# A change to a kernel

A Trainium2 kernel in Tile. Each change is traced through the code before it is run; then its result is given, and at the end why.

## The inputs

From the reference program:

~~~python
D_MODEL = 1024
BATCH = 1
SEQ = 256
DEPTH = 2
CTX_LEN = 256
GRID_W = 64
N_BRANCH = 3
BRANCH_W = 512
MLA_HEADS = 8
MLA_NOPE = 64
MLA_ROPE = 32
MLA_QK = MLA_NOPE + MLA_ROPE
MLA_V = BRANCH_W // MLA_HEADS
MLA_Q_LORA = 256
MLA_KV_LORA = 128
GLA_HEADS = 4
GLA_DK = (D_MODEL // 2) // GLA_HEADS
GLA_DV = BRANCH_W // GLA_HEADS
GLA_GATE_RANK = 16
GLA_GATE_NORMALIZER = 16.0
RET_HEADS = 4
RET_DK = BRANCH_W // RET_HEADS
RET_DV = BRANCH_W // RET_HEADS
D_FF = 2816
CONV_W = 3
CHUNK = 64
Q_BLOCK = 128
ROPE_THETA = 10000.0
RET_THETA = 10000.0
EPS = 1e-6
F32 = jnp.float32
N_IN = sum(width for _, width in IN_LAYOUT)
CTX_SIDE = ('mla_kv', 'mla_kr', 'gla_k', 'gla_v', 'gla_rf', 'gla_rb', 'ret_k', 'ret_v')
QUERY_SIDE = ('mla_q', 'gla_q', 'gla_g', 'ret_q', 'ret_g', 'gate_mla', 'gate_gla', 'gate_ret')
kernel_name = 'hybrid_mla_gla_retention_dit_block'
_drawn_inputs = setup_inputs
def setup_inputs(seed: int = 0) -> dict:
    key = jax.random.key(seed)
    ks = iter(jax.random.split(key, 32))
    def nrm(shape, scale):
        return scale * jax.random.normal(next(ks), shape, F32)
    def gain(shape):
        return 1.0 + nrm(shape, 0.02)
    L, D = DEPTH, D_MODEL
    ret_base = jnp.log(-jnp.log1p(-(2.0 ** (-5.0 - jnp.arange(RET_HEADS, dtype=F32)))))
    return {
        'x': nrm((BATCH, SEQ, D), 1.0),
        'c': nrm((BATCH, D), 1.0),
        'ctx': nrm((BATCH, CTX_LEN, D), 1.0),
        'c_ctx': nrm((D,), 1.0),
        'w_ada': nrm((L, D, 6 * D), 0.5 * D ** -0.5),
        'b_ada': nrm((L, 6 * D), 0.02),
        'norm1_w': gain((L, D)),
        'norm2_w': gain((L, D)),
        'w_in': nrm((L, D, N_IN), D ** -0.5),
        'b_gate': nrm((L, N_BRANCH, D), 0.02),
        'mla_q_norm_a': gain((L, MLA_Q_LORA)),
        'mla_w_qb': nrm((L, MLA_Q_LORA, MLA_HEADS * MLA_QK), MLA_Q_LORA ** -0.5),
        'mla_kv_norm_a': gain((L, MLA_KV_LORA)),
        'mla_w_kvb': nrm((L, MLA_KV_LORA, MLA_HEADS * (MLA_NOPE + MLA_V)), MLA_KV_LORA ** -0.5),
        'mla_q_norm': gain((L, MLA_QK)),
        'mla_k_norm': gain((L, MLA_QK)),
        'gla_w_gk2': nrm((L, 2, GLA_GATE_RANK, GLA_HEADS * GLA_DK), GLA_GATE_RANK ** -0.5),
        'gla_b_gk': nrm((L, 2, GLA_HEADS * GLA_DK), 0.1),
        'gla_o_norm': gain((L, GLA_DV)),
        'ret_decay': ret_base + nrm((L, 2, RET_HEADS), 0.01),
        'w_branch': nrm((L, N_BRANCH, BRANCH_W, D), BRANCH_W ** -0.5),
        'w_out': nrm((L, D, D), D ** -0.5),
        'w_ffn_in': nrm((L, D, 2 * D_FF), D ** -0.5),
        'w_dw': nrm((L, CONV_W, D_FF), CONV_W ** -0.5),
        'b_dw': nrm((L, D_FF), 0.02),
        'w_ffn_out': nrm((L, D_FF, D), D_FF ** -0.5),
    }
def setup_inputs(seed=0):
    import zlib
    import numpy as np
    out = dict(_drawn_inputs(seed))
    spreads = {}
    factors = {'norm1_w': 6.446,
     'norm2_w': 5.993,
     'b_gate': 8.0,
     'mla_q_norm_a': 8.0,
     'mla_kv_norm_a': 8.0,
     'mla_q_norm': 8.0,
     'mla_k_norm': 8.0,
     'gla_b_gk': 7.675,
     'gla_o_norm': 8.0,
     'b_dw': 8.0}
    for name, (base, spread) in spreads.items():
        noise = np.random.default_rng([zlib.crc32(name.encode()), seed]).standard_normal(out[name].shape)
        drawn = base * np.exp(spread * noise) if base else spread * noise
        out[name] = jnp.asarray(drawn.astype(out[name].dtype))
    for name, factor in factors.items():
        out[name] = (out[name] * factor).astype(out[name].dtype)
    return out
~~~

## The kernel

This version passes the check below. Parts that the changes do not touch are left out, as marked.

~~~python
import math
from contextlib import ExitStack
import numpy as np
import concourse.bass as bass
import concourse.tile as tile
from concourse import mybir
from concourse._compat import with_exitstack
F32 = mybir.dt.float32
F32R = mybir.dt.float32r
I32 = mybir.dt.int32
U8 = mybir.dt.uint8
AF = mybir.ActivationFunctionType
ALU = mybir.AluOpType
AX = mybir.AxisListType
D = 1024
KD = 8
L = 2
T = 512
NH_MLA, NOPE, ROPE, QK = 8, 64, 32, 96
NH = 4
DK = 128
CHUNK = 64
DFF = 2816
NFF = DFF // 128
FF_SPLIT = (0, 12, 22)
EPS = 1e-6
ROPE_PERM = list(range(0, 8)) + list(range(16, 24)) + list(range(8, 16)) + list(range(24, 32))
C_MQ, C_MKV, C_MKR = 0, 256, 384
C_GQ, C_GK, C_GV, C_GG = 416, 928, 1440, 1952
C_RF = 2464
C_RQ, C_RK, C_RV, C_RG = 2496, 3008, 3520, 4032
C_GATE = 4544
P_N1, P_N2, P_BG, P_QNA, P_KVNA, P_BGK, P_ON = 0, 8, 16, 40, 42, 43, 51
P_WDW, P_BDW, P_QN, P_KN, P_RD, P_QNR, P_KNR = 52, 118, 140, 141, 142, 150, 182
NPAR = 214
K_ID, K_R, K_COS, K_SIN, K_C32, K_S32 = 0, 128, 640, 1152, 1664, 1728
NCST = 1792
def unit_order():
    u = [("mla", i) for i in range(4)]
    def inputs(k, q, vg, p):
        return ([("b", k, 2 * p + h) for h in range(2)] + [("b", q, 2 * p + h) for h in range(2)]
                + [("vg", vg, p, i) for i in range(4)])
    for p in range(2):
        u += inputs(C_GK, C_GQ, C_GV, p)
    for p in range(2):
        u += inputs(C_RK, C_RQ, C_RV, p)
    for n in range(3):
        for i in range(4):
# ... lines 49 to 55 left out
UNITS = unit_order()
UIDX = {u: i for i, u in enumerate(UNITS)}
NU = len(UNITS)
@with_exitstack
def kernel_body(ctx, tc, wu, wada, bada, hin, cond, cst, msk, par, wqb, wkvb, wgk2, out, dbg=None):
    nc = tc.nc
    PE, ACT, DVE, POOL = nc.tensor, nc.scalar, nc.vector, nc.gpsimd
    PS = bass.MemoryType.PSUM
    cpool = ctx.enter_context(tc.tile_pool(name="cpool", bufs=1))
    wp = ctx.enter_context(tc.tile_pool(name="wp", bufs=3))
    up = ctx.enter_context(tc.tile_pool(name="up", bufs=23))
    s1 = ctx.enter_context(tc.tile_pool(name="s1", bufs=10))
    dp = ctx.enter_context(tc.tile_pool(name="dp", bufs=1, space=bass.MemoryType.DRAM))
    tp = ctx.enter_context(tc.tile_pool(name="tp", bufs=8))
    t2 = ctx.enter_context(tc.tile_pool(name="t2", bufs=10))
    st = ctx.enter_context(tc.tile_pool(name="st", bufs=18))
    pm = ctx.enter_context(tc.tile_pool(name="pm", bufs=4, space=PS))
    pd = ctx.enter_context(tc.tile_pool(name="pd", bufs=4, space=PS))
    cnt = [0]
    def nm(s):
        cnt[0] += 1
        return f"{s}{cnt[0]}"
    def U(shape, dt=F32):
        return up.tile(shape, dt, tag="u", name=nm("u"))
    def TT(shape, dt=F32):
        return tp.tile(shape, dt, tag="t", name=nm("t"))
    def T2(shape, dt=F32):
        return t2.tile(shape, dt, tag="t2", name=nm("s"))
    def S1(shape, dt=F32):
        return s1.tile(shape, dt, tag="s1", name=nm("x"))
    def ST(n, dt=F32):
        return st.tile([128, n], dt, tag="st", name=nm("st"))
    def PM(shape=(128, 512)):
        return pm.tile(list(shape), F32, tag="m", name=nm("pm"))
    def PD(shape=(128, 512)):
        return pd.tile(list(shape), F32, tag="d", name=nm("pd"))
    cs = cpool.tile([128, NCST], F32, name="cs")
    nc.sync.dma_start(out=cs, in_=cst)
    mk = cpool.tile([128, 2, 128], U8, name="mk")
    mkf = T2([128, 2, 128])
    nc.sync.dma_start(out=mkf, in_=msk)
    DVE.tensor_copy(out=mk, in_=mkf)
    pr = [cpool.tile([128, NPAR], F32, name=f"pr{l}") for l in range(L)]
    for l in range(L):
        nc.sync.dma_start(out=pr[l], in_=par[l])
    ident = cs[:, K_ID:K_ID + 128]
    rel = cs[:, K_R:K_R + 512].rearrange("p (j i) -> p j i", j=2)
    cosT = cs[:, K_COS:K_COS + 512]
# ... lines 104 to 106 left out
    resetf = cpool.tile([128, 512], F32, name="resetf")
    POOL.memset(resetf, 1.0)
    POOL.memset(resetf.rearrange("p (c t) -> p c t", t=CHUNK)[:, :, 0:1], 0.0)
    lnc = cpool.tile([128, 1], F32, name="lnc")
    POOL.memset(lnc, -0.5 * math.log(DK))
    def rsqrt(ss, n, scale):
        v, y, t = ST(n), ST(n, I32), ST(n)
        DVE.tensor_scalar(out=v, in0=ss, scalar1=scale, scalar2=EPS, op0=ALU.mult, op1=ALU.add)
        DVE.tensor_scalar(out=y, in0=v.bitcast(I32), scalar1=1, scalar2=None, op0=ALU.logical_shift_right)
        DVE.tensor_scalar(out=y, in0=y, scalar1=-1.0, scalar2=float(0x5F3759DF), op0=ALU.mult, op1=ALU.add)
        yf = y.bitcast(F32)
        r = ST(n)
        for i in range(3):
            DVE.tensor_tensor(out=t, in0=yf, in1=yf, op=ALU.mult)
            DVE.scalar_tensor_tensor(out=t, in0=t, scalar=-0.5, in1=v, op0=ALU.mult, op1=ALU.mult)
            DVE.scalar_tensor_tensor(out=(r if i == 2 else yf), in0=t, scalar=1.5, in1=yf, op0=ALU.add, op1=ALU.mult)
        return r
    def split(hi, lo, src):
        ACT.activation(out=hi, in_=src, func=AF.Copy)
        DVE.tensor_tensor(out=lo, in0=src, in1=hi.bitcast(F32), op=ALU.subtract)
    def mm3(o, lh, ll, rh, rl, start, stop, **kw):
        PE.matmul(o, lh, rh, start=start, stop=False, **kw)
        PE.matmul(o, lh, rl, start=False, stop=False, **kw)
        PE.matmul(o, ll, rh, start=False, stop=stop, **kw)
    def wunit(l, key, n=1024):
        raw = wp.tile([128, 1024], F32, tag="raw", name=nm("raw"))
        nc.sync.dma_start(out=raw[:, :n], in_=wu[l, UIDX[key], :, :n])
        hi = wp.tile([128, 1024], F32R, tag="wh", bufs=3, name=nm("wh"))
        lo = wp.tile([128, 1024], F32R, tag="wl", bufs=3, name=nm("wl"))
        split(hi[:, :n], lo[:, :n], raw[:, :n])
        return hi, lo
    side = []
    bg = []
    def step(q):
        try:
            return next(q[0])
        except StopIteration:
            q.pop(0)
            return 0
    def advance(ns):
        if bg:
            step(bg)
        while side and ns > 0:
            ns -= step(side)
    def finish(g, q):
        while any(x is g for x in q):
            step(q)
    cnd = cpool.tile([128, KD, 32], F32, name="cnd")
    POOL.memset(cnd, 0.0)
    craw = ST(16)
    nc.sync.dma_start(out=craw, in_=cond)
    cth = ST(16)
    ACT.activation(out=cth, in_=craw, func=AF.Tanh, scale=0.5)
    DVE.tensor_scalar(out=cth, in0=cth, scalar1=1.0, scalar2=0.5, op0=ALU.add, op1=ALU.mult)
    DVE.tensor_tensor(out=cnd[:, :, 0:2], in0=craw.rearrange("p (k s) -> p k s", s=2),
                      in1=cth.rearrange("p (k s) -> p k s", s=2), op=ALU.mult)
    modT = [cpool.tile([128, 6, KD, 2], F32, name=f"modT{l}") for l in range(L)]
    scr = dp.tile([L, 2, 2, 1024], F32, name="scr")
    def ada(l, g):
        ps = PD()
        for k in range(KD):
            raws = []
            for jp in range(2):
                raw = wp.tile([128, 1024], F32, tag="raw", name=nm("raw"))
                nc.sync.dma_start(out=raw, in_=wada[l, g, k, jp])
                raws.append(raw)
            for j in range(4):
                PE.matmul(ps[32 * j:32 * j + 32, :], cnd[:, k, :], raws[j // 2][:, (j % 2) * 512:(j % 2 + 1) * 512],
                          start=(k == 0), stop=(k == KD - 1), tile_position=(0, 32 * j))
            yield 1200
        br = T2([128, 512])
        nc.sync.dma_start(out=br, in_=bada[l, g])
        row = T2([128, 512])
        DVE.tensor_tensor(out=row, in0=ps, in1=br, op=ALU.add)
        tps = PD()
        for c in range(4):
            PE.transpose(tps[:, c * 128:(c + 1) * 128], row[:, c * 128:(c + 1) * 128], ident)
        src = tps.rearrange("p (c j r) -> p j c r", c=4, r=32)
        dst = modT[l][:, 2 * g:2 * g + 2].rearrange("p a (h c) s -> p (a h) c s", c=4)
        for j in range(4):
            DVE.tensor_copy(out=dst[:, j], in_=src[:, j, :, 0:2])
        for j in ((), (0, 1), (2, 3))[g]:
            nc.sync.dma_start(out=scr[l, g - 1, :, (j % 2) * 512:(j % 2 + 1) * 512], in_=row[32 * j:32 * j + 2, :])
        yield 500
    def gate_bcast(l, which):
        G = []
        for s in range(2 if l == 0 else 1):
            t = TT([128, 1024])
            nc.sync.dma_start(out=t, in_=scr[l, which, s:s + 1, :].to_broadcast([128, 1024]))
            G.append(t)
        return G
    def mod_cols(l, which):
        c0, w0 = (0, P_N1) if which == 0 else (3, P_N2)
        A = st.tile([128, KD, 2], F32, tag="modA", bufs=2, name=nm("modA"))
        DVE.scalar_tensor_tensor(out=A, in0=modT[l][:, c0 + 1], scalar=1.0,
                                 in1=pr[l][:, w0:w0 + 8].unsqueeze(2).to_broadcast([128, KD, 2]),
                                 op0=ALU.add, op1=ALU.mult)
        return A, modT[l][:, c0]
    def new_aT():
        return [U([128, 2, 512], F32R) for _ in range(4)], [U([128, 2, 512], F32R) for _ in range(4)]
    def norm_tile(h, t, A, B, aT):
        s = 0 if t < 2 else 1
        junk = TT([128, 1024])
# ... lines 210 to 213 left out
        DVE.tensor_scalar(out=hn, in0=h, scalar1=r, scalar2=None, op0=ALU.mult)
        for b in range(2):
# ... lines 216 to 228 left out
            for i in range(2):
                split(aT[0][2 * b + i][:, :, t * 128:(t + 1) * 128], aT[1][2 * b + i][:, :, t * 128:(t + 1) * 128],
                      af[:, 2 * i:2 * i + 2])
    def aTs(aT, k, a, b):
        return aT[0][k // 2][:, k % 2, a:b], aT[1][k // 2][:, k % 2, a:b]
    SIDE = [0.45]
    def bunit(l, key, aT, n0, parts=None):
        hi, lo = wunit(l, key)
        ps = PM()
        for a, b in parts or ((0, n0),):
            for k in range(KD):
                ah, al = aTs(aT, k, a, b)
                mm3(ps[:, a:b], hi[:, k * 128:(k + 1) * 128], lo[:, k * 128:(k + 1) * 128], ah, al, k == 0, k == KD - 1)
        advance(24 * n0 / 2.4 * SIDE[0])
        return ps
    def agroup(l, keys, aT, tiles, lhs=None, w=512, cols=None):
        pss = {t: PM() for t in tiles}
        for i, key in enumerate(keys):
            hi, lo = wunit(l, key, 2 * w)
            for t in tiles:
                c0, c1 = cols(t) if cols else (0, w)
                o = pss[t][:, :c1 - c0]
                for kk in range(2):
                    k = 2 * key[-1] + kk
                    ah, al = lhs(k, t) if lhs else aTs(aT, k, t * 128, (t + 1) * 128)
                    wh, wl = hi[:, kk * w + c0:kk * w + c1], lo[:, kk * w + c0:kk * w + c1]
                    first, last = (i == 0 and kk == 0), (i == len(keys) - 1 and kk == 1)
                    PE.matmul(o, ah, wh, start=first, stop=False)
                    PE.matmul(o, ah, wl, start=False, stop=False)
                    PE.matmul(o, al, wh, start=False, stop=last)
            advance(6 * len(tiles) * w / 2.4 * SIDE[0])
        return pss
    def mla_prepare(l):
        S = {}
        S["wqb"] = [TT([128, 768]) for _ in range(2)]
        for k in range(2):
            nc.sync.dma_start(out=S["wqb"][k], in_=wqb[l, k])
        S["wkv"] = TT([128, 1024])
        nc.sync.dma_start(out=S["wkv"], in_=wkvb[l])
        S["kT"] = [U([128, 2, 512]) for _ in range(4)]
        S["v"] = [U([128, 2, 512]) for _ in range(2)]
        S["rT"] = cpool.tile([32, 512], F32, tag="rT", name=nm("rT"))
        S["qT"] = {}
        p = pr[l]
        ct = cpool.tile([128, 2, 2, 2, 32], F32, tag="ropet", name=nm("ropet"))
        wl = cpool.tile([128, 2], F32, tag="ropew", name=nm("ropew"))
        for i, c0 in enumerate((P_QNR, P_KNR)):
            w = p[:, c0:c0 + 32]
            wsw = w.rearrange("p (x d) -> p x d", x=2)[:, ::-1, :]
            for t in range(2):
                POOL.tensor_tensor(out=ct[:, i, t, 0], in0=c32[:, t], in1=w, op=ALU.mult)
                POOL.tensor_tensor(out=ct[:, i, t, 1].rearrange("p (x d) -> p x d", x=2),
                                   in0=s32[:, t].rearrange("p (x d) -> p x d", x=2), in1=wsw, op=ALU.mult)
        POOL.tensor_copy(out=wl, in_=p[:, P_QN:P_QN + 2])
        POOL.memset(wl[64:96], 1.0)
        S["ct"], S["wl"] = ct, wl
        return S
    def mla_prep_tile(l, S, t, ps, with_q):
        p = pr[l]
        mt = T2([128, 448])
        ACT.activation(out=mt[:, (0 if with_q else 256):448], in_=ps[:, :(448 if with_q else 192)], func=AF.Copy)
        junk = T2([128, 512])
        kr2 = ST(1)
        ss = ST(2)
        if with_q:
            ACT.activation(out=junk[:, 0:256], in_=mt[:, 0:256], func=AF.Square, scale=1.0 / 16, accum_out=ss[:, 0:1])
        else:
            POOL.memset(ss, 1.0)
        ACT.activation(out=junk[:, 256:384], in_=mt[:, 256:384], func=AF.Square, scale=128 ** -0.5, accum_out=ss[:, 1:2])
        ACT.activation(out=junk[:, 384:416], in_=mt[:, 384:416], func=AF.Square, accum_out=kr2)
        r = rsqrt(ss, 2, 1.0)
        if with_q:
            DVE.tensor_scalar(out=mt[:, 0:256], in0=mt[:, 0:256], scalar1=r[:, 0:1], scalar2=None, op0=ALU.mult)
        DVE.tensor_scalar(out=mt[:, 256:384], in0=mt[:, 256:384], scalar1=r[:, 1:2], scalar2=None, op0=ALU.mult)
        yield 0
        tps = PD()
        if with_q:
            PE.transpose(tps[:, 0:128], mt[:, 0:128], ident)
            PE.transpose(tps[:, 128:256], mt[:, 128:256], ident)
        PE.transpose(tps[:, 256:384], mt[:, 256:384], ident)
        PE.transpose(tps[0:32, 384:512], mt[:, 416:448], ident)
        cT = T2([128, 3, 128])
        if with_q:
            for k in range(2):
                DVE.tensor_scalar(out=cT[:, k], in0=tps[:, k * 128:(k + 1) * 128], scalar1=p[:, P_QNA + k:P_QNA + k + 1],
                                  scalar2=None, op0=ALU.mult)
        ACT.activation(out=cT[:, 2], in_=tps[:, 256:384], func=AF.Copy, scale=p[:, P_KVNA:P_KVNA + 1])
        ACT.activation(out=S["rT"][:, t * 128:(t + 1) * 128], in_=tps[0:32, 384:512], func=AF.Copy)
        yield 440
        ssq = ST(16)
        if not with_q:
            POOL.memset(ssq[:, 0:8], 1.0)
        psk = PD()
        PE.matmul(psk, cT[:, 2], S["wkv"][:, 0:512], start=True, stop=True)
        j2 = T2([128, 512])
        ACT.activation(out=j2, in_=psk, func=AF.Square)
        DVE.tensor_reduce(out=ssq[:, 8:16], in_=j2.rearrange("p (h d) -> p h d", h=8), axis=AX.X, op=ALU.add)
        DVE.tensor_scalar(out=ssq[:, 8:16], in0=ssq[:, 8:16], scalar1=kr2, scalar2=None, op0=ALU.add)
        kn = TT([128, 8, 96])
        DVE.tensor_copy(out=kn[:, :, 0:64], in_=psk.rearrange("p (h d) -> p h d", h=8))
        yield 850
        psv = PD()
        PE.matmul(psv, cT[:, 2], S["wkv"][:, 512:1024], start=True, stop=True)
        ACT.activation(out=S["v"][t // 2][:, t % 2, :], in_=psv, func=AF.Copy)
        yield 850
        if with_q:
            qn = TT([128, 8, 96])
            for hf in range(2):
                psq = PD()
                for k in range(2):
                    PE.matmul(psq[:, :384], cT[:, k], S["wqb"][k][:, hf * 384:(hf + 1) * 384], start=(k == 0), stop=(k == 1))
                j3 = T2([128, 384])
                ACT.activation(out=j3, in_=psq[:, :384], func=AF.Square)
                DVE.tensor_reduce(out=ssq[:, 4 * hf:4 * hf + 4], in_=j3.rearrange("p (h d) -> p h d", h=4), axis=AX.X, op=ALU.add)
# ... lines 343 to 347 left out
        def rope(x, i):
            a, b = ct[:, i, t, 0], ct[:, i, t, 1]
            t1 = T2([128, 8, 32])
            tt = T2([128, 8, 2, 16])
            n = x.shape[1]
            DVE.tensor_tensor(out=tt[:, :n], in0=x.rearrange("p h (x d) -> p h x d", x=2)[:, :, ::-1, :],
                              in1=b.rearrange("p (x d) -> p x d", x=2).unsqueeze(1).to_broadcast([128, n, 2, 16]), op=ALU.mult)
            DVE.tensor_tensor(out=t1[:, :n], in0=x, in1=a.unsqueeze(1).to_broadcast([128, n, 32]), op=ALU.mult)
            DVE.tensor_tensor(out=x, in0=t1[:, :n], in1=tt[:, :n].rearrange("p h x d -> p h (x d)"), op=ALU.add)
# ... lines 357 to 359 left out
        DVE.tensor_tensor(out=kn[:, :, 0:64], in0=kn[:, :, 0:64], in1=rs[:, 8:16].unsqueeze(2).to_broadcast([128, 8, 64]), op=ALU.mult)
        DVE.tensor_tensor(out=kn[:, :, 64:96], in0=mt[:, 384:416].unsqueeze(1).to_broadcast([128, 8, 32]),
                          in1=rs[:, 8:16].unsqueeze(2).to_broadcast([128, 8, 32]), op=ALU.mult)
# ... lines 363 to 367 left out
        wcol = (lambda i: wl[0:96, i:i + 1]) if lat else (lambda i: p[0:96, P_QN + i:P_QN + i + 1])
# ... lines 369 to 385 left out
    def mla_attend(l, S, t, y):
        lat = t < 2
        nk = 4 if lat else 2
        k0 = 0 if lat else 256
        W = nk * 128
        kbase = 0 if lat else 2
        psy = PD((128, 4, 128))
        qT = S["qT"].pop(t)
        sc = QK ** -0.5
        for h in range(8):
            ps = PD()
            PE.matmul(ps[:, :W], qT[:, h, :], S["kT"][h // 2][0:96, h % 2, k0:k0 + W], start=True, stop=True)
            mx = ST(1)
            DVE.tensor_reduce(out=mx, in_=ps[:, :W], axis=AX.X, op=ALU.max)
            DVE.tensor_scalar(out=mx, in0=mx, scalar1=-sc, scalar2=None, op0=ALU.mult)
            P = T2([128, 512])
            sm = ST(1)
            ACT.activation(out=P[:, :W], in_=ps[:, :W], func=AF.Exp, scale=sc, bias=mx, accum_out=sm)
            DVE.reciprocal(out=sm, in_=sm)
            DVE.tensor_scalar(out=P[:, :W], in0=P[:, :W], scalar1=sm, scalar2=None, op0=ALU.mult)
            yield 1.66 * W
            pst = PD()
            for k in range(nk):
                PE.transpose(pst[:, k * 128:(k + 1) * 128], P[:, k * 128:(k + 1) * 128], ident)
            PT = T2([128, 4, 128])
            ACT.activation(out=PT[:, :nk], in_=pst[:, :W].rearrange("p (k i) -> p k i", i=128), func=AF.Copy)
            yield 110 * nk
            r0 = 64 * (h % 2)
            for k in range(nk):
                kk = kbase + k
                PE.matmul(psy[r0:r0 + 64, h // 2, :], S["v"][kk // 2][:, kk % 2, h * 64:(h + 1) * 64], PT[:, k],
                          start=(k == 0), stop=(k == nk - 1), tile_position=(0, r0))
            yield 150 * nk
        s, tt = t // 2, t % 2
        for pp in range(2):
            split(y[s][pp][:, 0, :, tt * 128:(tt + 1) * 128], y[s][pp][:, 1, :, tt * 128:(tt + 1) * 128], psy[:, 2 * pp:2 * pp + 2])
    def new_y(nq):
        return [[U([128, 2, 2, 256], F32R) for _ in range(2)] for _ in range(nq)]
    def head_norm(l, psy, g, y, wcol):
        junk = T2([128, 2, 2, 128])
        ss = ST(4)
        ACT.activation(out=junk, in_=psy, func=AF.Square)
        DVE.tensor_reduce(out=ss, in_=junk.rearrange("p t h d -> p (t h) d"), axis=AX.X, op=ALU.add)
        r = rsqrt(ss, 4, 1.0 / 128)
        yt = T2([128, 2, 2, 128])
        for t in range(2):
            for h in range(2):
                DVE.scalar_tensor_tensor(out=yt[:, t, h], in0=psy[:, t, h], scalar=r[:, 2 * t + h:2 * t + h + 1],
                                         in1=g[:, t, h * 128:(h + 1) * 128], op0=ALU.mult, op1=ALU.mult)
        yield 0
        pst = PD((128, 2, 256))
        for h in range(2):
            for t in range(2):
                PE.transpose(pst[:, h, t * 128:(t + 1) * 128], yt[:, t, h], ident)
        hi, lo = y[:, 0], y[:, 1]
        ACT.activation(out=hi, in_=pst, func=AF.Copy, scale=wcol)
        DVE.scalar_tensor_tensor(out=lo, in0=pst, scalar=wcol, in1=hi.bitcast(F32), op0=ALU.mult, op1=ALU.subtract)
        yield 440
    def gla(l, p, M, rT, with_ctx_q, y):
        w2 = T2([32, 2, 256])
        nc.sync.dma_start(out=w2, in_=wgk2[l, :, :, 256 * p:256 * (p + 1)])
        la = []
        for d in range(2):
            x = U([128, 2, 512])
            mneg = TT([128, 2, 512])
            for hh in range(2):
                pz = PD()
                PE.matmul(pz, w2[:, d, hh * 128:(hh + 1) * 128], rT, start=True, stop=True)
                c0 = P_BGK + 4 * d + 2 * p + hh
                b = pr[l][:, c0:c0 + 1]
                ACT.activation(out=x[:, hh], in_=pz, func=AF.Abs, bias=b)
                DVE.tensor_scalar(out=mneg[:, hh], in0=pz, scalar1=b, scalar2=0.0, op0=ALU.add, op1=ALU.min)
                yield 850
            ACT.activation(out=x, in_=x, func=AF.Exp, scale=-1.0)
            la.append((x, mneg))
        for d in range(2):
            x, mneg = la[d]
            ACT.activation(out=x, in_=x, func=AF.Ln, bias=1.0)
            DVE.tensor_tensor(out=x, in0=x, in1=mneg, op=ALU.subtract)
            for hh in range(2):
                seg = x[:, hh]
                if d == 1:
                    seg = seg[:, ::-1]
                DVE.tensor_tensor_scan(out=seg, data0=resetf, data1=seg, initial=0.0, op0=ALU.mult, op1=ALU.add)
            la[d] = x
        yield 0
        ch = [x.rearrange("p h (c t) -> p h c t", t=CHUNK) for x in la]
        last = [ch[0][:, :, :, CHUNK - 1:CHUNK], ch[1][:, :, :, 0:1]]
        dc = []
        for d in range(2):
            e = ST(16).rearrange("p (h c) -> p h c", h=2)
            ACT.activation(out=e, in_=last[d].rearrange("p h c o -> p h (c o)"), func=AF.Exp, scale=-1.0 / 16)
            dc.append(e)
        Sst = [None, None]
        for s in (1, 0):
            with_q = s == 0 or with_ctx_q
            v = M["vg"][s][:, 0]
            kk = M["kq"][s][:, 0]
            sl = slice(256 * s, 256 * s + 256)
            kdT = []
            for d in range(2):
                kd = T2([128, 2, 256])
                DVE.tensor_tensor(out=kd.rearrange("p h (c t) -> p h c t", t=CHUNK), in0=ch[d][:, :, 4 * s:4 * s + 4],
                                  in1=last[d][:, :, 4 * s:4 * s + 4].to_broadcast([128, 2, 4, CHUNK]), op=ALU.subtract)
                ACT.activation(out=kd, in_=kd, func=AF.Exp, scale=1.0 / 16)
                DVE.tensor_tensor(out=kd, in0=kd, in1=kk, op=ALU.mult)
                kt = T2([128, 2, 2, 128])
                pst = PD((128, 2, 2, 128))
                for t in range(2):
                    for h in range(2):
                        PE.transpose(pst[:, t, h], kd[:, h, t * 128:(t + 1) * 128], ident)
                ACT.activation(out=kt, in_=pst, func=AF.Copy)
                yield 440
# ... lines 499 to 560 left out
    def ret_decay(l):
        lg = st.tile([128, 2, 4], F32, tag="lg", bufs=2, name=nm("lg"))
        nlg = st.tile([128, 2, 4], F32, tag="nlg", bufs=2, name=nm("nlg"))
        b256 = st.tile([128, 2, 4], F32, tag="b256", bufs=2, name=nm("b256"))
        ACT.activation(out=nlg, in_=pr[l][:, P_RD:P_RD + 8].rearrange("p (d h) -> p d h", d=2), func=AF.Exp)
        DVE.tensor_scalar(out=lg, in0=nlg, scalar1=-1.0, scalar2=None, op0=ALU.mult)
        DVE.tensor_scalar(out=b256, in0=lg, scalar1=256.0, scalar2=-0.5 * math.log(DK), op0=ALU.mult, op1=ALU.add)
        return lg, nlg, b256
    def ret(l, p, M, rd, with_ctx_q, y):
        lg, nlg, b256 = rd
        for s in ((1, 0) if with_ctx_q else (0,)):
            po = PD((128, 2, 2, 128))
            for hh in range(2):
                h = 2 * p + hh
                dm = T2([128, 2, 256])
                d2 = T2([128, 2, 256])
                DVE.tensor_scalar(out=dm, in0=rel, scalar1=0.0, scalar2=lg[:, 0, h:h + 1], op0=ALU.max, op1=ALU.mult)
                DVE.tensor_scalar(out=d2, in0=rel, scalar1=0.0, scalar2=nlg[:, 1, h:h + 1], op0=ALU.min, op1=ALU.mult)
                DVE.tensor_tensor(out=dm, in0=dm, in1=d2, op=ALU.add)
                ACT.activation(out=dm, in_=dm, func=AF.Exp, bias=lnc)
                parts = [(s, dm)]
                if s == 0:
                    dx = T2([128, 2, 256])
                    dy = T2([128, 2, 256])
                    ACT.activation(out=dx, in_=rel, func=AF.Exp, scale=lg[:, 0, h:h + 1], bias=b256[:, 0, h:h + 1])
                    ACT.activation(out=dy, in_=rel, func=AF.Exp, scale=nlg[:, 1, h:h + 1], bias=b256[:, 1, h:h + 1])
                    DVE.tensor_tensor(out=dx, in0=dx, in1=dy, op=ALU.add)
                    parts.append((1, dx))
                for ks, dmat in parts:
                    psa = PD((128, 2, 256))
                    for j in range(2):
                        PE.matmul(psa[:, j], M["kq"][ks][:, 0, hh, j * 128:(j + 1) * 128], M["kq"][s][:, 1, hh], start=True, stop=True)
                    DVE.tensor_tensor(out=dmat, in0=psa, in1=dmat, op=ALU.mult)
                    yield 860
                for t in range(2):
                    n = 0
                    for ks, ad in parts:
                        for j in range(2):
                            PE.matmul(po[:, t, hh], ad[:, j, t * 128:(t + 1) * 128], M["vg"][ks][:, 0, j, hh * 128:(hh + 1) * 128],
                                      start=(n == 0), stop=(n == 2 * len(parts) - 1))
                            n += 1
                    yield 225 * n
            yield from head_norm(l, po, M["vg"][s][:, 1], y[s], half)
    half = cpool.tile([128, 1], F32, name="half")
    POOL.memset(half, 0.5)
    onh = []
    for l in range(L):
        o = cpool.tile([128, 1], F32, name=f"onh{l}")
# ... lines 609 to 611 left out
    for l in range(L):
        o = cpool.tile([128, 24], F32, name=f"bgh{l}")
        POOL.tensor_scalar(out=o, in0=pr[l][:, P_BG:P_BG + 24], scalar1=0.5, scalar2=None, op0=ALU.mult)
        bgh.append(o)
    def load_h(t):
        h = U([128, 1024])
        nc.sync.dma_start(out=h, in_=hin[t])
        return h
    for _ in ada(0, 0):
        pass
    A1, B1 = mod_cols(0, 0)
    aT = new_aT()
# ... lines 624 to 626 left out
    def mixer_inputs(l, p, ck, cq, cvg, aT, nq, evac):
        ns = nq // 256
        M = {"kq": [U([128, 2, 2, 256]) for _ in range(2)], "vg": [U([128, 2, 2, 256]) for _ in range(2)]}
        for i, (c0, n0) in enumerate(((ck, T), (cq, nq))):
            for hh in range(2):
                ps = bunit(l, ("b", c0, 2 * p + hh), aT, n0)
                evac(ps, [M["kq"][s][:, i, hh] for s in range(n0 // 256)])
        pv = agroup(l, [("vg", cvg, p, i) for i in range(4)], aT, (2, 3, 0, 1), cols=lambda t: (0, 512 if t // 2 < ns else 256))
        for t in (2, 3, 0, 1):
            vg = M["vg"][t // 2]
            ACT.activation(out=vg[:, 0, t % 2], in_=pv[t][:, 0:256], func=AF.Copy)
            if t // 2 < ns:
                th = S1([128, 256])
                ACT.activation(out=th, in_=pv[t][:, 256:512], func=AF.Tanh, scale=0.5)
                DVE.scalar_tensor_tensor(out=vg[:, 1, t % 2], in0=th, scalar=1.0, in1=pv[t][:, 256:512], op0=ALU.add, op1=ALU.mult)
        return M
    def evac_gla(ps, dst):
        for s, d in enumerate(dst):
            ACT.activation(out=d, in_=ps[:, s * 256:(s + 1) * 256], func=AF.Copy)
    def evac_ret(ps, dst):
        n0 = 256 * len(dst)
        t1, tq = T2([128, 512]), T2([128, 512])
        DVE.tensor_tensor(out=t1[:, :n0], in0=ps[:, :n0], in1=cosT[:, :n0], op=ALU.mult)
        DVE.tensor_tensor(out=tq[0:64, :n0], in0=ps[64:128, :n0], in1=sinT[0:64, :n0], op=ALU.mult)
        DVE.tensor_tensor(out=tq[64:128, :n0], in0=ps[0:64, :n0], in1=sinT[64:128, :n0], op=ALU.mult)
        for s, d in enumerate(dst):
            DVE.tensor_tensor(out=d, in0=t1[:, s * 256:(s + 1) * 256], in1=tq[:, s * 256:(s + 1) * 256], op=ALU.add)
    RATES = [(1.15, 1.15, 0.8, 0.6, 0.6, 0.6, 0.6), (1.0, 1.0, 0.8, 0.6, 0.6, 0.6, 0.6)]
    hres = None
    for l in range(L):
        full = l == 0
        nq = T if full else 256
        qt = (2, 3, 0, 1) if full else (0, 1)
        ns = 2 if full else 1
        p = pr[l]
        rates = RATES[l]
        S = mla_prepare(l)
        rd = ret_decay(l)
        pss = agroup(l, [("mla", i) for i in range(4)], aT, (2, 3, 0, 1), w=448,
                     cols=lambda t: (0 if full or t < 2 else 256, 448))
        ymla = new_y(ns)
        def mla_gen(l=l, S=S, pss=pss, full=full, ymla=ymla):
            for t in (2, 3, 0, 1):
                yield from mla_prep_tile(l, S, t, pss[t], full or t < 2)
            for t in ((2, 3, 0, 1) if full else (0, 1)):
                yield from mla_attend(l, S, t, ymla)
        g_mla = mla_gen()
        side.append(g_mla)
        bgs = []
        if full:
            bgs = [ada(0, 1), ada(0, 2)]
            bg.extend(bgs)
        gens = []
        def y_pair(y, p_):
            return [y[s][p_] for s in range(ns)]
        SIDE[0] = rates[0]
        ygla = None
        for p_ in range(2):
            M = mixer_inputs(l, p_, C_GK, C_GQ, C_GV, aT, nq, evac_gla)
            if ygla is None:
                ygla = new_y(ns)
            g = gla(l, p_, M, S["rT"], full, y_pair(ygla, p_))
            side.append(g)
            gens.append(g)
        finish(g_mla, side)
        m = []
        def merge(n, y):
            for i in range(4):
                if n == 0:
                    m.append(U([128, 2, 512]))
                if n == 2:
                    mh.append(U([128, 2, 512], F32R))
                    ml.append(U([128, 2, 512], F32R))
                sg = {}
                for f in (2 * i, 2 * i + 1):
                    ps = bunit(l, ("gate", n, f), aT, nq)
                    sg[f] = m[i][:, f % 2, :nq] if n == 0 else T2([128, 512])[:, :nq]
                    ACT.activation(out=sg[f], in_=ps[:, :nq], func=AF.Tanh, scale=0.5, bias=bgh[l][:, 8 * n + f:8 * n + f + 1])
                hi, lo = wunit(l, ("br", n, i))
                for ff in range(2):
                    f = 2 * i + ff
                    ps = PM()
                    for s in range(ns):
                        for k in range(4):
                            c = (ff * 4 + k) * 128
                            yy = y[s][k // 2]
                            mm3(ps[:, s * 256:(s + 1) * 256], hi[:, c:c + 128], lo[:, c:c + 128], yy[:, 0, k % 2], yy[:, 1, k % 2],
                                k == 0, k == 3)
                    advance(12 * nq / 2.4 * SIDE[0])
                    DVE.scalar_tensor_tensor(out=sg[f], in0=sg[f], scalar=1.0, in1=ps[:, :nq], op0=ALU.add, op1=ALU.mult)
                    x = m[i][:, ff, :nq]
                    if n:
                        DVE.tensor_tensor(out=x, in0=x, in1=sg[f], op=ALU.add)
                    if n == 2:
                        hi_, lo_ = mh[i][:, ff, :nq], ml[i][:, ff, :nq]
                        ACT.activation(out=hi_, in_=x, func=AF.Copy, scale=0.5)
                        DVE.scalar_tensor_tensor(out=lo_, in0=x, scalar=0.5, in1=hi_.bitcast(F32), op0=ALU.mult, op1=ALU.subtract)
        mh, ml = [], []
        SIDE[0] = rates[1]
        merge(0, ymla)
        SIDE[0] = rates[2]
        M = mixer_inputs(l, 0, C_RK, C_RQ, C_RV, aT, nq, evac_ret)
        yret = new_y(ns)
        g = ret(l, 0, M, rd, full, y_pair(yret, 0))
        side.append(g)
        for x in gens:
            finish(x, side)
        SIDE[0] = rates[3]
        merge(1, ygla)
        SIDE[0] = rates[4]
        M = mixer_inputs(l, 1, C_RK, C_RQ, C_RV, aT, nq, evac_ret)
        g2 = ret(l, 1, M, rd, full, y_pair(yret, 1))
        side.append(g2)
        finish(g, side)
        SIDE[0] = rates[5]
        finish(g2, side)
        merge(2, yret)
        for x in bgs:
            finish(x, bg)
        G1 = gate_bcast(l, 0)
        if full:
            hres = [load_h(t) for t in range(4)]
        A2, B2 = mod_cols(l, 1)
        def resid(pss, c, Gm):
            for t in pss:
                s = t // 2
                tmp = T2([128, 512])
                DVE.tensor_tensor(out=tmp, in0=pss[t], in1=Gm[s][:, c * 512:(c + 1) * 512], op=ALU.mult)
                hx = hres[t][:, c * 512:(c + 1) * 512]
                DVE.tensor_tensor(out=hx, in0=hx, in1=tmp, op=ALU.add)
        def half_lhs(k, t):
            return mh[k // 2][:, k % 2, t * 128:(t + 1) * 128], ml[k // 2][:, k % 2, t * 128:(t + 1) * 128]
        aT = new_aT()
        for ts in (((2, 3), (0, 1)) if full else ((0, 1),)):
            for c in range(2):
                po = agroup(l, [("wo", c, i) for i in range(4)], None, ts, lhs=half_lhs)
                resid(po, c, G1)
            for t in ts:
                norm_tile(hres[t], t, A2, B2, aT)
        bgs = []
        if full:
            bgs = [ada(1, g) for g in range(3)]
            bg.extend(bgs)
# ... lines 770 to 806 left out
def _c(a):
    return np.ascontiguousarray(a, dtype=np.float32)
def host_inputs(inp):
    f = {k: np.asarray(v) for k, v in inp.items()}
    w_in, w_br, w_out, w_fi, w_fo = f["w_in"], f["w_branch"], f["w_out"], f["w_ffn_in"], f["w_ffn_out"]
    wu = np.zeros((L, NU, 128, 1024), np.float32)
    def colmajor(w, c0):
        return w[:, c0:c0 + 128].reshape(8, 128, 128).transpose(1, 0, 2).reshape(128, 1024)
    def rowpair(w, i, c0, n):
        return w[256 * i:256 * (i + 1), c0:c0 + n].reshape(2, 128, n).transpose(1, 0, 2).reshape(128, 2 * n)
    for l in range(L):
# ... lines 818 to 856 left out
    cst[:, K_COS:K_COS + 512] = np.tile(np.cos(ang), (2, 1))
# ... lines 858 to 863 left out
    C = np.concatenate([np.cos(ar), np.cos(ac), np.cos(ar), np.cos(ac)], 1)
# ... lines 865 to 869 left out
    same = (j // CHUNK) == (i // CHUNK)
    msk = np.stack([same & (j <= i), same & (j > i)], 1).astype(np.float32)
    par = np.zeros((L, 128, NPAR), np.float32)
    def put(c0, a):
        par[:, :, c0:c0 + a.shape[2]] = a
    def cols(a):
        return a.reshape(L, -1, 128).transpose(0, 2, 1)
# ... lines 877 to 886 left out
    for c0, cr, k in ((P_QN, P_QNR, "mla_q_norm"), (P_KN, P_KNR, "mla_k_norm")):
# ... lines 888 to 900 left out
def kernel(**inputs):
    import concourse.bacc as _bacc
    from concourse.bass_utils import run_bass_kernel_spmd as _run
    arrays = host_inputs(inputs)
    nc = _bacc.Bacc("TRN2", target_bir_lowering=False, num_devices=1)
    args = [nc.dram_tensor(f"in_{k}_dram", a.shape, mybir.dt.from_np(a.dtype), kind="ExternalInput").ap()
            for k, a in arrays.items()]
    out = nc.dram_tensor("out_0_dram", (2, 128, 1024), F32, kind="ExternalOutput").ap()
    with tile.TileContext(nc) as tc:
        kernel_body(tc, *args, out)
    r = _run(nc, [{f"in_{k}_dram": a for k, a in arrays.items()}], core_ids=[0])
    return r.results[0]["out_0_dram"].reshape(1, 256, 1024)
~~~

## The check

Each version is built for the chip and then run in the instruction-level simulator with its race detector on. The run must end, and the outputs must be finite and agree with the reference within bounds. A version can fail by a data race, a semaphore race, a deadlock, NaN or inf, wrong values, a read of memory that it has not written, or a refusal by the build. The simulator fills memory that was never written with NaN and refuses most reads of bytes that still belong to an earlier tile. Tile gives a tile its slot at its first write; tiles of one tag take their slots in the order in which the code first writes them, while other ready work may be reordered; a deadlock over slots is found when the kernel is built.

## Change 1, to the kernel above

~~~diff
--- before.py
+++ after.py
@@ -69,8 +69,8 @@
     tp = ctx.enter_context(tc.tile_pool(name="tp", bufs=8))
     t2 = ctx.enter_context(tc.tile_pool(name="t2", bufs=10))
     st = ctx.enter_context(tc.tile_pool(name="st", bufs=18))
-    pm = ctx.enter_context(tc.tile_pool(name="pm", bufs=4, space=PS))
-    pd = ctx.enter_context(tc.tile_pool(name="pd", bufs=4, space=PS))
+    pm = ctx.enter_context(tc.tile_pool(name="pm", bufs=8, space=PS))
+    pd = pm
     cnt = [0]
     def nm(s):
         cnt[0] += 1
@@ -88,7 +88,7 @@
     def PM(shape=(128, 512)):
         return pm.tile(list(shape), F32, tag="m", name=nm("pm"))
     def PD(shape=(128, 512)):
-        return pd.tile(list(shape), F32, tag="d", name=nm("pd"))
+        return pd.tile(list(shape), F32, tag="m", name=nm("pd"))
     cs = cpool.tile([128, NCST], F32, name="cs")
     nc.sync.dma_start(out=cs, in_=cst)
     mk = cpool.tile([128, 2, 128], U8, name="mk")
@@ -258,8 +258,7 @@
                     PE.matmul(o, al, wh, start=False, stop=last)
             advance(6 * len(tiles) * w / 2.4 * SIDE[0])
         return pss
-    def mla_prepare(l):
-        S = {}
+    def mla_prepare(l, S):
         S["wqb"] = [TT([128, 768]) for _ in range(2)]
         for k in range(2):
             nc.sync.dma_start(out=S["wqb"][k], in_=wqb[l, k])
@@ -267,7 +266,6 @@
         nc.sync.dma_start(out=S["wkv"], in_=wkvb[l])
         S["kT"] = [U([128, 2, 512]) for _ in range(4)]
         S["v"] = [U([128, 2, 512]) for _ in range(2)]
-        S["rT"] = cpool.tile([32, 512], F32, tag="rT", name=nm("rT"))
         S["qT"] = {}
         p = pr[l]
         ct = cpool.tile([128, 2, 2, 2, 32], F32, tag="ropet", name=nm("ropet"))
@@ -283,10 +281,15 @@
         POOL.memset(wl[64:96], 1.0)
         S["ct"], S["wl"] = ct, wl
         return S
-    def mla_prep_tile(l, S, t, ps, with_q):
+    def mla_evac(S, t, ps, with_q):
+        mt = S["mt"][t // 2][:, t % 2]
+        ACT.activation(out=mt[:, (0 if with_q else 256):448], in_=ps[:, :(448 if with_q else 192)], func=AF.Copy)
+        tps = PD()
+        PE.transpose(tps[0:32, 0:128], mt[:, 416:448], ident)
+        ACT.activation(out=S["rT"][:, t * 128:(t + 1) * 128], in_=tps[0:32, 0:128], func=AF.Copy)
+    def mla_prep_tile(l, S, t, with_q):
         p = pr[l]
-        mt = T2([128, 448])
-        ACT.activation(out=mt[:, (0 if with_q else 256):448], in_=ps[:, :(448 if with_q else 192)], func=AF.Copy)
+        mt = S["mt"][t // 2][:, t % 2]
         junk = T2([128, 512])
         kr2 = ST(1)
         ss = ST(2)
@@ -306,14 +309,12 @@
             PE.transpose(tps[:, 0:128], mt[:, 0:128], ident)
             PE.transpose(tps[:, 128:256], mt[:, 128:256], ident)
         PE.transpose(tps[:, 256:384], mt[:, 256:384], ident)
-        PE.transpose(tps[0:32, 384:512], mt[:, 416:448], ident)
         cT = T2([128, 3, 128])
         if with_q:
             for k in range(2):
                 DVE.tensor_scalar(out=cT[:, k], in0=tps[:, k * 128:(k + 1) * 128], scalar1=p[:, P_QNA + k:P_QNA + k + 1],
                                   scalar2=None, op0=ALU.mult)
         ACT.activation(out=cT[:, 2], in_=tps[:, 256:384], func=AF.Copy, scale=p[:, P_KVNA:P_KVNA + 1])
-        ACT.activation(out=S["rT"][:, t * 128:(t + 1) * 128], in_=tps[0:32, 384:512], func=AF.Copy)
         yield 440
         ssq = ST(16)
         if not with_q:
@@ -441,7 +442,7 @@
         ACT.activation(out=hi, in_=pst, func=AF.Copy, scale=wcol)
         DVE.scalar_tensor_tensor(out=lo, in0=pst, scalar=wcol, in1=hi.bitcast(F32), op0=ALU.mult, op1=ALU.subtract)
         yield 440
-    def gla(l, p, M, rT, with_ctx_q, y):
+    def gla_decay(l, p, rT, res):
         w2 = T2([32, 2, 256])
         nc.sync.dma_start(out=w2, in_=wgk2[l, :, :, 256 * p:256 * (p + 1)])
         la = []
@@ -468,7 +469,9 @@
                     seg = seg[:, ::-1]
                 DVE.tensor_tensor_scan(out=seg, data0=resetf, data1=seg, initial=0.0, op0=ALU.mult, op1=ALU.add)
             la[d] = x
+        res.extend(la)
         yield 0
+    def gla(l, p, M, la, with_ctx_q, y):
         ch = [x.rearrange("p h (c t) -> p h c t", t=CHUNK) for x in la]
         last = [ch[0][:, :, :, CHUNK - 1:CHUNK], ch[1][:, :, :, 0:1]]
         dc = []
@@ -651,7 +654,8 @@
         DVE.tensor_tensor(out=tq[64:128, :n0], in0=ps[0:64, :n0], in1=sinT[64:128, :n0], op=ALU.mult)
         for s, d in enumerate(dst):
             DVE.tensor_tensor(out=d, in0=t1[:, s * 256:(s + 1) * 256], in1=tq[:, s * 256:(s + 1) * 256], op=ALU.add)
-    RATES = [(1.15, 1.15, 0.8, 0.6, 0.6, 0.6, 0.6), (1.0, 1.0, 0.8, 0.6, 0.6, 0.6, 0.6)]
+    RATES = [dict(G0=0.4, G1=0.85, R0=0.85, R1=0.6, m1=0.8, m2=0.8, m0=0.8),
+             dict(G0=0.4, G1=0.85, R0=0.85, R1=0.6, m1=1.0, m2=1.0, m0=1.0)]
     hres = None
     for l in range(L):
         full = l == 0
@@ -660,47 +664,61 @@
         ns = 2 if full else 1
         p = pr[l]
         rates = RATES[l]
-        S = mla_prepare(l)
+        S = {"mt": [U([128, 2, 512]) for _ in range(2)], "rT": cpool.tile([32, 512], F32, tag="rT", name=nm("rT"))}
         rd = ret_decay(l)
         pss = agroup(l, [("mla", i) for i in range(4)], aT, (2, 3, 0, 1), w=448,
                      cols=lambda t: (0 if full or t < 2 else 256, 448))
-        ymla = new_y(ns)
-        def mla_gen(l=l, S=S, pss=pss, full=full, ymla=ymla):
-            for t in (2, 3, 0, 1):
-                yield from mla_prep_tile(l, S, t, pss[t], full or t < 2)
-            for t in ((2, 3, 0, 1) if full else (0, 1)):
-                yield from mla_attend(l, S, t, ymla)
-        g_mla = mla_gen()
-        side.append(g_mla)
+        for t in (2, 3, 0, 1):
+            mla_evac(S, t, pss[t], full or t < 2)
         bgs = []
         if full:
             bgs = [ada(0, 1), ada(0, 2)]
             bg.extend(bgs)
-        gens = []
         def y_pair(y, p_):
             return [y[s][p_] for s in range(ns)]
-        SIDE[0] = rates[0]
-        ygla = None
-        for p_ in range(2):
-            M = mixer_inputs(l, p_, C_GK, C_GQ, C_GV, aT, nq, evac_gla)
-            if ygla is None:
-                ygla = new_y(ns)
-            g = gla(l, p_, M, S["rT"], full, y_pair(ygla, p_))
+        def put(g):
             side.append(g)
-            gens.append(g)
-        finish(g_mla, side)
+            return g
+        la = [[], []]
+        g_la = put(gla_decay(l, 0, S["rT"], la[0]))
+        SIDE[0] = rates["G0"]
+        M = mixer_inputs(l, 0, C_GK, C_GQ, C_GV, aT, nq, evac_gla)
+        finish(g_la, side)
+        ygla = new_y(ns)
+        g0 = put(gla(l, 0, M, la[0], full, y_pair(ygla, 0)))
+        g_la = put(gla_decay(l, 1, S["rT"], la[1]))
+        SIDE[0] = rates["G1"]
+        M = mixer_inputs(l, 1, C_GK, C_GQ, C_GV, aT, nq, evac_gla)
+        finish(g_la, side)
+        g1 = put(gla(l, 1, M, la[1], full, y_pair(ygla, 1)))
+        SIDE[0] = rates["R0"]
+        M = mixer_inputs(l, 0, C_RK, C_RQ, C_RV, aT, nq, evac_ret)
+        yret = new_y(ns)
+        r0 = put(ret(l, 0, M, rd, full, y_pair(yret, 0)))
+        SIDE[0] = rates["R1"]
+        M = mixer_inputs(l, 1, C_RK, C_RQ, C_RV, aT, nq, evac_ret)
+        r1 = put(ret(l, 1, M, rd, full, y_pair(yret, 1)))
+        finish(g1, side)
+        mla_prepare(l, S)
+        ymla = new_y(ns)
+        def mla_gen(l=l, S=S, full=full, ymla=ymla):
+            for t in (2, 3, 0, 1):
+                yield from mla_prep_tile(l, S, t, full or t < 2)
+            for t in ((2, 3, 0, 1) if full else (0, 1)):
+                yield from mla_attend(l, S, t, ymla)
+        g_mla = put(mla_gen())
         m = []
         def merge(n, y):
             for i in range(4):
+                if n == 1:
+                    m.append(U([128, 2, 512]))
                 if n == 0:
-                    m.append(U([128, 2, 512]))
-                if n == 2:
                     mh.append(U([128, 2, 512], F32R))
                     ml.append(U([128, 2, 512], F32R))
                 sg = {}
                 for f in (2 * i, 2 * i + 1):
                     ps = bunit(l, ("gate", n, f), aT, nq)
-                    sg[f] = m[i][:, f % 2, :nq] if n == 0 else T2([128, 512])[:, :nq]
+                    sg[f] = m[i][:, f % 2, :nq] if n == 1 else T2([128, 512])[:, :nq]
                     ACT.activation(out=sg[f], in_=ps[:, :nq], func=AF.Tanh, scale=0.5, bias=bgh[l][:, 8 * n + f:8 * n + f + 1])
                 hi, lo = wunit(l, ("br", n, i))
                 for ff in range(2):
@@ -715,32 +733,20 @@
                     advance(12 * nq / 2.4 * SIDE[0])
                     DVE.scalar_tensor_tensor(out=sg[f], in0=sg[f], scalar=1.0, in1=ps[:, :nq], op0=ALU.add, op1=ALU.mult)
                     x = m[i][:, ff, :nq]
-                    if n:
+                    if n != 1:
                         DVE.tensor_tensor(out=x, in0=x, in1=sg[f], op=ALU.add)
-                    if n == 2:
+                    if n == 0:
                         hi_, lo_ = mh[i][:, ff, :nq], ml[i][:, ff, :nq]
                         ACT.activation(out=hi_, in_=x, func=AF.Copy, scale=0.5)
                         DVE.scalar_tensor_tensor(out=lo_, in0=x, scalar=0.5, in1=hi_.bitcast(F32), op0=ALU.mult, op1=ALU.subtract)
         mh, ml = [], []
-        SIDE[0] = rates[1]
+        SIDE[0] = rates["m1"]
+        merge(1, ygla)
+        finish(r1, side)
+        SIDE[0] = rates["m2"]
+        merge(2, yret)
+        finish(g_mla, side)
         merge(0, ymla)
-        SIDE[0] = rates[2]
-        M = mixer_inputs(l, 0, C_RK, C_RQ, C_RV, aT, nq, evac_ret)
-        yret = new_y(ns)
-        g = ret(l, 0, M, rd, full, y_pair(yret, 0))
-        side.append(g)
-        for x in gens:
-            finish(x, side)
-        SIDE[0] = rates[3]
-        merge(1, ygla)
-        SIDE[0] = rates[4]
-        M = mixer_inputs(l, 1, C_RK, C_RQ, C_RV, aT, nq, evac_ret)
-        g2 = ret(l, 1, M, rd, full, y_pair(yret, 1))
-        side.append(g2)
-        finish(g, side)
-        SIDE[0] = rates[5]
-        finish(g2, side)
-        merge(2, yret)
         for x in bgs:
             finish(x, bg)
         G1 = gate_bcast(l, 0)
~~~

### Trace

1. Hunks in order.
- Pools: `pm` gets `bufs=8`, `pd = pm`, `PD` takes tag "m": one tag over 8 PSUM banks.
- `mla_prepare(l, S)`: loses `S = {}` and `rT`.
- `mla_evac`: new; copies `ps` to `S["mt"]` (tag "u"), transposes columns 416:448 through a `PD`, writes `rT`.
- `mla_prep_tile`: `mt` is a view of `S["mt"]`; the `rT` lines go.
- `gla` splits into `gla_decay` (`w2`, `x` tag "u", `mneg` tag "t") and `gla`.
- `RATES` becomes dicts.
- Layer body: order G0, G1, R0, R1, `mla_prepare`, merges 1, 2, 0; local `put`.
- `merge`: `m` made at n==1, `mh`/`ml` at n==0.

2. PSUM space. Before 4+4 banks, now 8 slots of [128,512] fp32, 2 KiB each: 16 KiB, the whole of PSUM per the Trainium skill, "PSUM — Partial Sum Buffer". The total is equal. No pool's SBUF `bufs` changes.

3. PSUM slots live at once. In `agroup` four `pss` tiles stay open over the `advance` calls. Background `ada` holds `ps` over 8 yields plus `tps`: at most 2, with `tps` read before its yield. A side generator in the printed code holds `psy` or `po` plus one or two short tiles; `pz`, `psa`, `psk` are read before their yields. Worst printed case 4+1+2 = 7, or 8 with a transient. In `merge`, `ps = PM()` is held over `advance`: 1+1+3. The PSUM use of `gla` lines 499 to 560 is left out. The printed lines fit.

4. `mla_evac`. For t=2, `with_q` false (layer 1): writes `mt[:, 256:448]` from `ps[:, :192]`, matching `cols` (256,448). The transpose reads 416:448, inside that. `mla_prep_tile` then reads 256:416 only when `with_q` is false. `rT` columns t*128.. are written for t = 2,3,0,1, all 512, before `gla_decay` is created. The normalising writes touch 0:384, so the earlier `rT` is the same data. ACT reads PSUM and writes SBUF; PE reads SBUF: legal.

5. `gla_decay` to `gla`. `gla` remains a generator, its body runs at first step. `finish(g_la, side)` precedes `put(gla(l, 0, ...))`, so `la[0]` has two entries by `res.extend(la)`. The second `finish(g_la, side)` steps `q[0]`, so `g0` drains first, then decay 1. Closed by those two lines.

6. `merge` arithmetic. n=1 writes `m = (tanh+1)*ps`, n=2 and n=0 add, n=0 splits into `mh`/`ml`. The sum is the same in another order. `finish(g1)`, `finish(r1)`, `finish(g_mla)` precede the merges that read `ygla`, `yret`, `ymla`. `merge(0)` runs at rate m2, with `side` empty: harmless.

7. Tag "u", 23 slots, layer 0 (`ns=2`, `nq=512`). Lifetimes: `aT` 8 tiles, read by `bunit` in every merge, so held to `merge(0)`. `mt` 2, `mt[0]` now held until the last `mla_prep_tile`. Each `M` 4. Each y 4. `kT` 4, `v` 2, `m` 4, decay `x` 2 per p.
- G0: 8+2+2+4 = 16.
- G1: adds `M` 4 and `ygla[.][0]` 2, then `x` 2: with `M(G0)` and its `x` released after `g0`, peak 22 or less from printed tiles.
- R0: `aT` 8, `mt` 2, `M(G1)` 4, `x` 2, `ygla` 2 to 4, `M(R0)` 4: 22 to 24 depending on how far `g1` has run; step 8 tests it.

8. How far does `g1` run in R0? Budget at 0.85: each `bunit` 24*512/2.4*0.85 = 4352, four of them 17408; `agroup` 6*4*512/2.4*0.85 = 4352, four of them. The yields of `gla` are mostly left out, so the position of its `ygla[1][1]`, `ygla[0][1]` writes cannot be fixed. `M(R0)` kq tiles are written at the first `evac`, vg after `agroup`. If `g1` ends by then, 8+2+4+4 = 18. If not, its first y write gives 8+2+4+2+3+2 = 21, then 22, then vg 24 while `g1` is unfinished in code order. A vg write waiting on a slot freed by later `g1` work that needs no new "u" tile can still be scheduled, since other ready work is reorderable. Undecided on printed lines.

9. R1 and after. With `g1` done: `aT` 8, `mt` 2, `ygla` 4, `M(R0)` 4, `M(R1)` 4 = 22, plus `yret[.][0]` as `r0` ends its s passes. Cost of `r0`: s=1, per head 860+2*450 = 1760, two heads plus 440 = 3960; s=0, per head 1720+1800 = 3520, total 7480; 11440 in all. R1 budget at 0.6: 8*3072 = 24576, so `r0` ends within about four `bunit`s if `g1` is done. Then `M(R0)` is released before vg of R1: 8+2+4+2+4 = 20. During: 8+2+4+4+2 kq+2 = 22. Fits.

10. `merge(1)`, rate 0.8. Per i: two `bunit` at 4096, two `advance` at 12*512/2.4*0.8 = 2048: 12288. Start: `aT` 8, `mt` 2, `ygla` 4, `yret` 2, `M(R1)` 4 = 20.
- i=0: `r1` (11440) runs; `yret` +2, `m[0]` +1 = 23; `M(R1)` released, 19. `advance` does not carry its overshoot, so the whole fourth one, 2048, is left for `mla_gen`.
- By i=1: prep tile cost visible 440+850+850 = 2140 plus left-out yields for q and transposes. Tile 2 writes `v[1]` (20) and, by lines 369 to 385, left out, presumably `kT`; `mla_attend` reads all four `kT` tiles, so they are written there or nowhere. `kT` 4 gives 24 with `m[1]` 25 counted from 19: 19+1+4+1 = 25.

11. Can a release rescue step 10? Live at that point: `aT` 8, `ygla` 4, `yret` 4, `mt` 2, `m[0]`, `m[1]`, `v[1]`, `kT` 4. `ygla` is released only after i=3, whose `sg[f] = m[3][...]` needs `m[3]` written. `aT` and `yret` last longer. `m[2]`, `m[3]` come in code order after `v[1]` and the `kT` tiles, since 12288 per trip covers a prep tile well before i=2. Needed before `ygla` frees: 8+4+4 (`yret`)+4 (`m`) = 20, plus `v[1]` and `kT` 4 = 25, before counting `mt`. `mt[1]` frees after tile 3, `mt[0]` only after tile 1, which needs `v[0]`. Even with both `mt` gone, 20+`kT` 4+`v` 2 = 26 > 23. `kT` and `v` free only after `mla_attend`, which ends by writing `ymla` tiles, also tag "u", while `m`, `aT`, `ygla`, `yret` stay. The same-tag write order forbids `m[3]` overtaking them. The waits form a cycle: `m[3]` needs a slot, slots need `ygla` released, and the last reads of `ygla` need PSUM slots, held by `ps` tiles that wait for `m` tiles.

12. Cross-check with the passing code at `merge(0)`: `aT` 8, two `M` 8 at most, `ymla` 4, `m` 4 with `kT`, `v` already gone and `M(G0)` draining; 23 was sized for that. The new order adds `kT`/`v` on top of two whole y sets.

13. Remaining places. Tag "t": `wqb` 2, `wkv` 1, `kn`, `qn`, within 8; `mneg` is released before. The `qT` allocation is left out. The local `put` does not touch `host_inputs`. Races between engines are ordered by Tile's tile dependencies.

14. Weighing. Values and first-write checks close in steps 4 to 6. Step 8 is an open risk of the same kind. Step 11 shows 26 tiles of tag "u" needed against `bufs=23` in layer 0's `merge(1)`, with fixed write order; even without all `kT` tiles, `v` and later `ymla` writes push the count. The forecast is a slot deadlock found at build.

Verdict before the run: it deadlocks (chance of passing: 7 in 100).

### Result

The version deadlocked.

~~~text
DeadlockException: Deadlock detected!
Tile ropet2004_10664 (needed by I-10666, InstTensorTensor from kernel.py::277) is waiting for a slot of tag 'ropet' of pool 'cpool' (bufs=1); all of that tag's slots are held by ropet528_2648.
Tile ropew2005_10665 (needed by I-10674, InstTensorCopy from kernel.py::280) is waiting for a slot of tag 'ropew' of pool 'cpool' (bufs=1); all of that tag's slots are held by ropew529_2649.
Tile u598_2979 (needed by I-3072, InstActivation from kernel.py::722) is waiting for a slot of tag 'u' of pool 'up' (bufs=23); all of that tag's slots are held by u173_931, u174_932, u175_933, u176_934, u25_197, u26_198, u27_199, u28_200, u29_201, u30_202, u31_203, u32_204, u431_2188, u432_2189, u433_2190, u434_2191, u522_2642, u523_2643, u524_2644, u525_2645, u527_2647, u534_2664, u81_409.
Tile wh822_3915 (needed by I-3917, InstActivation from kernel.py::125) is waiting for a slot of tag 'wh' of pool 'wp' (bufs=3); all of that tag's slots are held by wh725_3552, wh759_3691, wh792_3808.
Tile pd710_3492 (needed by I-3493, InstMatmult from kernel.py::340) is waiting for a slot of tag 'm' of pool 'pm' (bufs=8); all of that tag's slots are held by pd667_3308, pd708_3488, pm602_2986, pm620_3079, pm643_3170, pm662_3274, pm675_3327, pm707_3463.
Tile raw891_4215 (needed by I-4216, InstDMACopy from kernel.py::133) is waiting for a slot of tag 'raw' of pool 'wp' (bufs=3); all of that tag's slots are held by raw821_3913, raw851_4048, raw872_4133.
If the tiles on a line above must be live at the same time, raise bufs= for their tag or give some of them another tag.
  line 915, in kernel: with tile.TileContext(nc) as tc:
~~~

## Trying a fix

Step 11 found this cycle, though it closes at `m[1]`, `u598_2979`, written on line 722, rather than at `m[3]`. The 23 holders include `u522` to `u525` and `u527`, which are `kT` and `v[1]`, beside `ygla`, `yret` and `aT`. The other tags' waits follow.

~~~diff
--- before.py
+++ after.py
@@ -707,5 +707,4 @@
             for t in ((2, 3, 0, 1) if full else (0, 1)):
                 yield from mla_attend(l, S, t, ymla)
-        g_mla = put(mla_gen())
         m = []
         def merge(n, y):
@@ -744,4 +743,5 @@
         merge(1, ygla)
         finish(r1, side)
+        g_mla = put(mla_gen())
         SIDE[0] = rates["m2"]
         merge(2, yret)
~~~

`merge(1)` peaks at 23 "u" tiles. When `ygla` has gone, `merge(2)` starts MLA with `aT` 8, `yret` 4, `m` 4, `mt` 2, `kT` 4 and one `v`: 23. Later `ymla[1][1]` is a 24th, but it waits for `yret`, whose release needs no new "u" tile; up to four `psy` tiles then fit the 8 PSUM slots. The left-out lines, layer 1 with its two `hres` tiles, and this exact fit are the risks; passing is likelier than not. Chance of passing: 74 in 100.

The patched version passed the check.

The run confirms that starting `g_mla` after `merge(1, ygla)` and `finish(r1, side)` cures the slot cycle; the patched version was not run on a chip. The patch gives up the overlap of MLA with `merge(1)`, and keeps the new order of the branches and the overlap with `merge(2)`. The forecast's count for `merge(2)` assumes that no left-out line holds a "u" tile; a pass does not prove its peaks.

## Why change 1 failed

The check states the rule that decides: tiles of one tag are first written in code order, so a later tile of tag "u" cannot pass one that waits. A slot also stays taken until its tile's last use.

Before the change, `finish(g_mla, side)` came before any merge, so every read of `kT` and `v` was issued ahead of the first write of an `m` tile. No `m` tile then had to be written for those slots to come free.

On a chip. The build stops while the instructions are being ordered, so no program exists and nothing reaches a chip.

The trace in hindsight. Step 11 decided it: its chain from slots through `ygla` back to an `m` tile holds, and the run of the patched version bears it out. Its 26 is a demand summed over the phase; the build stopped earlier, when 23 slots were full.

Step 12 is false in "two `M` 8 at most, `ymla` 4, `m` 4" as a sum that 23 was sized for: with `aT` 8 it gives 24, and it omits `ygla`.

Step 10 placed the `kT` writes in left-out lines; the holders likely confirm that. Its 25 at `m[1]` is one too many: the message shows 23 slots held with `m[1]` waiting, a demand of 24. Only one holder, `u81`, is left for the `mt` pair, so one `mt` tile had already come free. Steps 3 and 8 rested on left-out `gla` lines. Step 8's doubt did not come true, since the patched version builds with R0 unchanged. The 8 held PSUM slots follow from the wait for `m[1]` and in turn keep the last `ygla` reads waiting; the patched version passes with `bufs=8`.

To carry over. When a change makes the working tiles of one branch overlap another phase, count the tiles of each shared tag that must be live together, in code write order. Compare that count with `bufs`.
